# A change to a kernel

A Trainium2 kernel in raw Bass. Each change is traced through the code before it is run; then its result is given, and at the end why.

## The inputs

From the reference program:

~~~python
D_MODEL = 2048
BATCH = 1
SEQ = 256
DEPTH = 1
MEM_LEN = 256
N_BRANCH = 4
MIX_WIDTH = D_MODEL // 4
NSA_HEAD_DIM = 64
NSA_HEADS = MIX_WIDTH // NSA_HEAD_DIM
NSA_KV_GROUPS = 2
NSA_GQA = NSA_HEADS // NSA_KV_GROUPS
NSA_N_BRANCH = 3
NSA_CMP_LEN = 32
NSA_CMP_STRIDE = 16
NSA_SEL_BLOCK = 64
NSA_N_SEL = 16
NSA_WINDOW = 512
NSA_Q_BLOCK = 128
NSA_FORCE_SCORE = 1e6
HGRN_HEAD_DIM = 128
HGRN_HEADS = MIX_WIDTH // HGRN_HEAD_DIM
HGRN_CHUNK = 64
HGRN_F_MIN = 1e-6
POOL_WINDOWS = (2, 4, 8, 16)
POOL_GROUPS = 4
POOL_GROUP_DIM = MIX_WIDTH // POOL_GROUPS
SG_CHUNK = 128
SG_HEADS = 4
SG_HEAD_DIM = MIX_WIDTH // SG_HEADS
X_HEADS = 4
X_HEAD_DIM = 128
X_WIDTH = X_HEADS * X_HEAD_DIM
D_FF = 5632
CONV_WIDTH = 3
LN_EPS = 1e-5
NEG_INF = -1e30
DEEPNORM_ALPHA = (2 * DEPTH) ** 0.25
DEEPNORM_BETA = (8 * DEPTH) ** -0.25
W_IN_COLS = sum(IN_SPLITS)
N_MEM = 256
MLSTM_WIDTH = D_MODEL // 2
MLSTM_HEADS = 4
MLSTM_HEAD_DIM = MLSTM_WIDTH // MLSTM_HEADS
MLSTM_CHUNK = 64
def setup_inputs(seed=0):
    out = dict(first_inputs(seed))
    for name, value in second_inputs(seed + 1).items():
        if name != "x":
            out[name + "_2"] = value
    return out
def setup_inputs(seed=0):
    import zlib
    import numpy as np
    out = dict(_drawn_inputs(seed))
    spreads = {}
    factors = {'nsa_cmp_pos': 2.89,
     'hgrn_norm_g': 6.471,
     'pool_scale': 4.862,
     'sg_ln_g': 8.0,
     'sg_ln_b': 8.0,
     'sg_b': 5.568,
     'mem_ln_g': 8.0,
     'mem_ln_b': 7.231,
     'ffn_conv_b': 8.0,
     'conv_b_2': 8.0,
     'mh_g_2': 8.0,
     'rel_bias_2': 3.138}
    for name, (base, spread) in spreads.items():
        noise = np.random.default_rng([zlib.crc32(name.encode()), seed]).standard_normal(out[name].shape)
        drawn = base * np.exp(spread * noise) if base else spread * noise
        out[name] = jnp.asarray(drawn.astype(out[name].dtype))
    for name, factor in factors.items():
        out[name] = (out[name] * factor).astype(out[name].dtype)
    return out
~~~

## The kernel

This version passes the check below. Parts that the changes do not touch are left out, as marked.

~~~python
import itertools
from contextlib import ExitStack, contextmanager
import numpy as np
import concourse.bass as bass
from concourse import mybir
F32 = mybir.dt.float32
F32R = mybir.dt.float32r
ALU = mybir.AluOpType
ACT = mybir.ActivationFunctionType
AX = mybir.AxisListType.X
P = 128
T = 256
NT = T // P
# ... lines 14 to 57 left out
KV1_COLS, GATE_COLS, SPARSE_GATES = 280, 8, 24
KV1_BLOCK = [("F", 0, P, 0, 0), ("F", P, P, 0, T), ("F", 2 * P, SPARSE_GATES, 0, 2 * T)]
# ... lines 60 to 69 left out
ROW_TILES = 3
ROW_AT, ROW_N = {}, [0] * ROW_TILES
for _t, _name, _r in ROWS:
    ROW_AT[_name] = (_t, ROW_N[_t])
    ROW_N[_t] += _r
# ... lines 75 to 81 left out
    core = np.concatenate([ident, tri, ones], 1)
# ... lines 83 to 104 left out
    at, n = {}, 0
    for k, v in parts.items():
        at[k] = (n, n + v.shape[1])
# ... lines 108 to 112 left out
    def at(self, key, k=1):
        self.n[key] = self.n.get(key, 0) + k
        return self.n[key] + self.off.get(key, 0)
# ... lines 116 to 142 left out
def two_blocks(nc, a, tables, out):
    tab_at, _ = shape_tables()
    ctx = ExitStack()
    with ctx:
        def place(name, at, shape, dt=F32):
# ... lines 148 to 169 left out
        core = place("core", C0, [P, 3 * P])
        pcol = place("pcol", C0 + 3 * P * 4, [P, ROW_TILES, P])
        ident, tri, ones = (core[:, P * j:P * j + P] for j in range(3))
        prow = place("prow", Y1 + 26 * KB, [P, ROW_TILES, P])
# ... lines 174 to 187 left out
        n_gate = place("n_gate", Y1 + 24 * KB, [P, NT, 24])
# ... lines 189 to 192 left out
        n_gt = place("n_gt", Y1 + 16 * KB, [SPARSE_GATES, T])
# ... lines 194 to 278 left out
        ps = ctx.enter_context(nc.psum_tensor("ps", [P, 8 * 512], F32))
        PC = 2048
        PT_ = 3072
        PO = 3584
        TURN_AT = (PT_, PC)
        CROSS_TURN_AT = ((PT_, 0), (1024, 1536))
        FLIP_AT = (PT_, PO, PC)
# ... lines 286 to 299 left out
        block_saved = sem("block_saved")
# ... lines 301 to 308 left out
        operand = sem("operand")
        core_in = sem("core_in")
        params_in = sem("params_in")
        params_turned = sem("params_turned")
# ... lines 313 to 325 left out
        shifted = sem("shifted")
        mapped = sem("mapped")
# ... lines 328 to 369 left out
        OPERANDS = ["turn_params", "nsa", "xa0", "xa1", "gates2", "ml0", "ml1", "di0", "di1"]
# ... lines 371 to 379 left out
        def col(name, c=0, n=1):
            t, r = ROW_AT[name]
            return pcol[:, t, r + c:r + c + n]
# ... lines 383 to 429 left out
        behind_sparse = Shadow("hgrn", "merge", [*narrow_blocks(g_q), *narrow_blocks(g_k), ("T", g_v), ("T", g_g),
                                                 *narrow_blocks(p_c), ("T", s_u), ("T", s_v)] + [("T", None)] * (4 * NB))
        behind_lstm = Shadow("mlstm1", "out2", [*narrow_blocks(l_in[1][0]), *narrow_blocks(l_in[1][1]), ("T", l_in[1][2]), ("T", l_in[1][3]),
                                                *(b for d in d_in for b in (*narrow_blocks(d[0]), *narrow_blocks(d[1]), ("T", d[2])))])
        block = ctx.enter_context(nc.Block())
# ... lines 435 to 592 left out
        def _(act):
# ... lines 594 to 620 left out
            def mapping(*ins):
                act.wait_ge(shifted, w.at("shifted"))
                for n, (dst, src, fn) in enumerate(ins):
                    x = act.activation(dst, src, fn)
                    if n == len(ins) - 1:
                        x.then_inc(mapped, 1)
# ... lines 627 to 674 left out
            def fill(shadow, k):
                hi(min(at_unit[0] + SLOTS, shadow.end) - w.n["unit"])
                while shadow is behind_sparse and gates[0] < (at_unit[0] - BASE["gates"]) // CB:
                    save_gates()
                at_unit[0] = shadow.upto(at_unit[0], k)
# ... lines 680 to 716 left out
            mapping((n_gate[:, :, :], n_gate[:, :, :], ACT.Sigmoid))
            act.wait_ge(block_saved, 5)
# ... lines 719 to 1038 left out
        def _(pe):
# ... lines 1040 to 1131 left out
            def narrow_column(hi=act_h, first_of=None):
                for half in range(2):
                    b = w.at("block")
                    pe.wait_ge(block_saved, b - 2)
                    narrow_products(2, hi, ((w.n["block"] - 1) % 2) * 1024, first_of if half == 0 else None)
            def column(parts=F_BLOCK, units=4, hi=act_h, lo=act_l, first_of=None, chunk=0, last=True, turning=None):
# ... lines 1138 to 1140 left out
                elif w.n["block"] > 2:
                    pe.wait_ge(block_saved, b - 2)
                products(parts, units, hi, lo, ((w.n["block"] - 1) % 2) * 1024, first_of=first_of, chunk=chunk,
                         last=last, turning=turning)
            def gate_columns():
                b = w.at("block")
                pe.wait_ge(block_saved, b - 2)
# ... lines 1148 to 1155 left out
            def fill(shadow, k):
                for unit in range(w.n["unit"], shadow.upto(w.n["unit"], k)):
                    n, u = shadow.place(unit)
                    kind, place = shadow.blocks[n]
                    if u == 0:
                        b = w.at("block")
                        if b - 2 <= FIRST_GATE or shadow is not behind_sparse:
                            pe.wait_ge(block_saved, b - 2)
                        else:
                            pe.wait_ge(gate_done, b - 2 - FIRST_GATE)
                    bank = ((w.n["block"] - 1) % 2) * 1024
                    if kind == "N":
                        narrow_products(u + 1, act_h, bank, begin=u)
                    else:
                        products(T_BLOCK, u + 1, act_h, act_l, bank, begin=u, last=u == CB - 1)
            def saved():
                pe.wait_ge(block_saved, w.now("block"))
            def mm(o, left, right, start, stop):
                return pe.matmul(o, left, right, start=start, stop=stop, skip_group_check=True)
            def turn(o, src, n=P):
                k = src.shape[0]
                return pe.matmul(o, src, ident[0:k, 0:k], start=True, stop=True, is_transpose=True, skip_group_check=True)
            def flip(name, q, bank=None):
                src = mtok if name == "memory" else tok
                pe.wait_ge(normed, w.at("normed", NT))
                if bank is None:
                    bank = 2048 + (q % 2) * 1024
                    if q > 1:
                        pe.wait_ge(piece_ready, pieces(name, q - 1))
                for c in range(CB):
                    for h in range(NT):
                        x = turn(ps[:, bank + c * T + h * P:bank + c * T + h * P + P], src[:, q, h, c * P:c * P + P])
                x.then_inc(flipped, 1)
            def flip_tile(name, i):
                q, h = i % NB, i // NB
                bank = FLIP_AT[i % 3]
                pe.wait_ge(normed, w.at("normed"))
                if i >= 3:
                    pe.wait_ge(piece_ready, pieces(name, i - 2))
                for c in range(CB):
                    x = turn(ps[:, bank + c * P:bank + c * P + P], tok[:, q, h, c * P:c * P + P])
                x.then_inc(flipped, 1)
            def tile_unit(unit, h, hi, lo, bank, chunk, first, last):
                slot = (unit - 1) % SLOTS
                for k in range(CB):
                    for n, (wt, op) in enumerate(((whi, hi), (whi, lo), (wlo, hi))):
                        x = mm(ps[:, bank + h * UNIT:bank + h * UNIT + UNIT], op[:, chunk + k, h * P:h * P + P], wt[:, slot, k, :],
                               first and k + n == 0, last and k == CB - 1 and n == 2)
                return x
            EARLY = ((0,), (1,), (2,), (3,))
            def stay_warm(bank, n):
                for _ in range(n):
                    mm(ps[:, bank:bank + 3 * P], ident, core[:, :], True, True)
            def turn_probs(s, heads, keys, banks=TURN_AT):
                if w.n.get("turned", 0) and banks is TURN_AT:
                    pe.wait_ge(turned_saved, w.now("turned"))
                for kt in range(-(-keys // P)):
                    kn = min(keys, P)
                    w.at("turned")
                    for j in range(heads):
                        o = banks[kt] + j * P
                        x = turn(ps[0:kn, o:o + P], s[:, j, kt * P:kt * P + kn])
                    x.then_inc(turned, 1)
            def probs_kept():
                pe.wait_ge(turned_saved, w.now("turned"))
            def turn_rows(src, blocks, bank=PC):
                pe.wait_ge(left_ready, w.at("left"))
                for j, (o, n, c) in enumerate(blocks):
                    x = turn(ps[:, bank + o:bank + o + P], src[:, n, c * P:c * P + P])
                x.then_inc(result_ready, 1)
            def make_bias(n, bank):
                first, heads = BIAS_HEADS[n]
                pe.wait_ge(small_in, 16 * SMALL["bias"])
                for h in range(heads):
                    x = mm(ps[:, bank + h * 512:bank + h * 512 + SKEW], b_rel[:, first + h:first + h + 1].to_broadcast([REL, P]),
                           b_hot[:, :], True, True)
                x.then_inc(bias_made, 1)
            pe.wait_ge(core_in, 16)
            stay_warm(1024, 2)
            w.at("block")
            halved_products(0, act_h, act_l, "x")
            products(F_BLOCK, 4, act_h, act_l, 0, first_of="x", begin=IN_HALVES)
            column()
            column(KV1_BLOCK, turning=("memory", EARLY))
            narrow_column(alt_h, "memory")
            pe.wait_ge(block_saved, w.now("block") - 2)
            for h in range(NT):
                turn(ps[:, PO + h * SPARSE_GATES:PO + (h + 1) * SPARSE_GATES], n_gt[:, h * P:h * P + P])
            for v in range(2):
                for h in range(NT):
                    x = turn(ps[:, PT_ + v * T + h * P:PT_ + v * T + h * P + P], n_vt[:, v, h * P:h * P + P])
            x.then_inc(result_ready, 1)
            w.at("block")
            pe.wait_ge(params_in, 16 * len(ROWS))
# ... lines 1250 to 1256 stand in the diff
            halves = [slice(64 * g, 64 * g + 64) for g in range(2)]
# ... lines 1258 to 1263 stand in the diff
                           l == 0, l == 31)
            x.then_inc(result_ready, 1)
            fill(behind_sparse, 1)
            pe.wait_ge(left_ready, w.at("left"))
            for g in range(2):
                r = slice(64 * g, 64 * g + 64)
                for qt in range(NT):
                    for br in range(3):
                        n = NCMP if br == 0 else P * (qt + 1)
                        keys = n_kc[r, 0:NCMP] if br == 0 else n_kv[r, br + 1, 0:n]
                        for j in range(4):
                            x = mm(ps[:, PC + j * T:PC + j * T + n], n_q[r, j, qt * P:qt * P + P], keys, True, True)
                        x.then_inc(result_ready, 1)
                        fill(behind_sparse, 2)
                        pe.wait_ge(left_ready, w.at("left"))
                        turn_probs(n_s, 4, n)
                        fill(behind_sparse, 1)
                        probs_kept()
                        for j in range(4):
                            o = ps[64 * (j % 2):64 * (j % 2) + 64, PO + (j // 2) * P:PO + (j // 2) * P + P]
                            for kt in range(-(-n // P)):
                                kn = min(n, P)
                                v = n_vc[0:NCMP, g, :] if br == 0 else n_v[:, br - 1, kt, 64 * g:64 * g + 64]
                                x = mm(o, v, n_pt[0:kn, kt, j * P:j * P + P], br == 0 and j < 2, br == 2 and kt == qt)
                    x.then_inc(result_ready, 1)
            for l in range(-1, 7):
                fill(behind_sparse, 4 if l < 0 else 3)
                pe.wait_ge(left_ready, w.at("left"))
                for h in range(4):
                    for n in range(NT):
                        c = h * T + n * P
                        kk = g_k[:, h, n * P:n * P + P] if l < 0 else g_kh[:, c:c + P]
                        qq = g_q[:, h, n * P:n * P + P] if l < 0 else g_qh[:, c:c + P]
                        x = mm(ps[:, PC + c:PC + c + P], kk, qq, True, True)
                x.then_inc(result_ready, 1)
            fill(behind_sparse, 3)
            pe.wait_ge(left_ready, w.at("left"))
            for h in range(4):
                x = mm(ps[:, PC + h * P:PC + h * P + P], g_kh[:, h * T:h * T + P], g_qh[:, h * T + P:h * T + T], True, True)
            x.then_inc(result_ready, 1)
            fill(behind_sparse, 2)
            pe.wait_ge(left_ready, w.at("left"))
            for n in range(NT):
                for h in range(4):
                    o = ps[:, PC + n * 512 + h * P:PC + n * 512 + h * P + P]
                    x = mm(o, g_a[:, h, n, :], g_v[:, n, h * P:h * P + P], h == 0, n == 0)
                    if n:
                        x = mm(o, g_p[:, h * P:h * P + P], g_v[:, 0, h * P:h * P + P], False, True)
            x.then_inc(result_ready, 1)
            fill(behind_sparse, 3)
            turn_rows(g_t[:, :].rearrange("p (n c) -> p n c", n=NT), [(c * T + n * P, n, c) for c in range(4) for n in range(NT)])
            fill(behind_sparse, 4)
            pe.wait_ge(left_ready, w.at("left"))
            for g in range(4):
                x = mm(ps[:, PC + g * T:PC + g * T + T], p_w[:, g, :], p_b[:, g, :], g % 2 == 0, True)
            x.then_inc(result_ready, 1)
            fill(behind_sparse, 4)
            pe.wait_ge(left_ready, w.at("left"))
            for g in range(4):
                x = turn(ps[:, PC + g * P:PC + g * P + P], s_w[:, g, :])
            x.then_inc(result_ready, 1)
            fill(behind_sparse, 3)
            pe.wait_ge(left_ready, w.at("left"))
            for n in range(NT):
                for g in range(4):
                    o = n * 512 + g * P
                    x = mm(ps[:, PC + o:PC + o + P], s_wt[:, g, :], s_v[:, n, g * P:g * P + P], g == 0, True)
            x.then_inc(result_ready, 1)
            fill(behind_sparse, 4)
            turn_rows(s_o, [(c * T + n * P, n, c) for c in range(4) for n in range(NT)])
            while w.n["unit"] < behind_sparse.end:
                fill(behind_sparse, 4)
            pe.wait_ge(piece_ready, pieces("branches"))
            for n in range(4):
                for cb in range(NB):
                    if n == 3 and cb > 1:
                        flip("mixed", cb - 2)
                    column(T_BLOCK, units=1, hi=alt_h, lo=alt_l, chunk=n * CB)
            flip("mixed", 2)
            def last_column(name, hi, lo):
# ... lines 1344 to 1503 left out
            answers = (PO, 512)
# ... lines 1505 to 1528 left out
            pe.wait_ge(block_saved, b - 2)
# ... lines 1530 to 1537 left out
            for h in range(NT):
                for c in range(3):
                    if h == 0:
                        pe.wait_ge(lo_done, first + c)
                        b = w.at("block")
                        if c < 2:
                            pe.wait_ge(block_saved, b - 2)
# ... lines 1545 to 1561 left out
            pe.wait_ge(block_saved, w.now("block") - 1)
# ... lines 1563 to 1571 left out
            for g in range(2):
# ... lines 1573 to 1578 left out
                for qt in range(NT):
# ... lines 1580 to 1595 left out
                    for j in range(2):
                        for kt in range(qt + 1):
                            x = mm(ps[:, PO + j * T:PO + j * T + T], l_pt[:, kt, j * P:j * P + P],
# ... lines 1599 to 1602 left out
            for g in range(2):
# ... lines 1604 to 1607 left out
                for qt in range(NT):
# ... lines 1609 to 1629 left out
                    for j in range(4):
                        for kt in range(qt + 1):
                            x = mm(ps[:, PO + j * P:PO + j * P + P], v[:, kt, j * P:j * P + P],
# ... lines 1633 to 1644 left out
            for head in range(4):
                b = w.at("block")
                pe.wait_ge(block_saved, b - 2)
# ... lines 1648 to 1652 left out
                pe.wait_ge(block_saved, b - 1)
# ... lines 1654 to 1701 left out
        def _(dve):
# ... lines 1703 to 1729 left out
            def lo_to(unit):
                lo(max(0, unit - w.n.get("rounded", 0)))
            def link(ins):
                ins.then_inc(dve_step, 1)
                dve.wait_ge(dve_step, w.at("step"))
            def tell(name, ins):
                told[0] += 1
                assert after(name) == told[0], name
                ins.then_inc(operand, 1)
                dve.wait_ge(operand, told[0])
            ahead = [0]
            def to_act(ins):
                ins.then_inc(shifted, 1)
                lo_to(ahead[0])
                dve.wait_ge(mapped, w.at("mapped"))
            def before(unit):
                lo_to(unit + SLOTS - 1)
                ahead[0] = unit + SLOTS
# ... lines 1748 to 1752 left out
            def copy(dst, src):
                return dve.tensor_copy(dst, src)
            def tt(dst, x, y, op):
                return dve.tensor_tensor(dst, x, y, op)
            def split(hi, low, src, name=None, piece=False):
                link(copy(hi, src))
# ... lines 1759 to 1762 left out
                elif name:
                    tell(name, x)
# ... lines 1765 to 1776 left out
            def kept(ins):
                ins.then_inc(block_saved, 1)
                dve.wait_ge(block_saved, w.now("block"))
# ... lines 1780 to 1794 left out
            def catch_up(shadow):
                while stored[0] < shadow.complete(at_unit[0]) and shadow.blocks[stored[0]][1] is not None:
# ... lines 1797 to 1799 left out
                    else:
                        kept(copy(dst[:, :, :], two(arrived(4))))
                    stored[0] += 1
            def fill(shadow, k):
                lo_to(at_unit[0])
                catch_up(shadow)
                ahead[0] = min(at_unit[0] + SLOTS, shadow.end)
                lo_to(ahead[0] - 1)
                at_unit[0] = shadow.upto(at_unit[0], k)
            def softmax(s, heads, n, gate=None, floor=False, weight=None, src=None):
# ... lines 1810 to 1814 left out
                to_act(tt(s, src, wide(m, n), ALU.subtract))
# ... lines 1816 to 1847 left out
            def deviation():
                for h in range(NT):
                    link(dve.bn_aggr(mv[:, h, :], bst[:, h, :]))
                to_act(dve.tensor_scalar(rstd[:, :], mv[:, :, 1], EPS, None, ALU.add))
# ... lines 1852 to 1877 left out
            def tile_deviation(h):
                link(dve.bn_aggr(mv[:, h, :], bst[:, h, :]))
                to_act(dve.tensor_scalar(rstd[:, h:h + 1], mv[:, h, 1:2], EPS, None, ALU.add))
                link(dve.reciprocal(rstd[:, h:h + 1], rstd[:, h:h + 1]))
            def tile_normal(name, h, which):
                for q in which:
                    c, x = slice(q * UNIT, (q + 1) * UNIT), tok[:, q, h, :]
                    dve.scalar_tensor_tensor(x, x, mv[:, h, 0:1], gain_t[name][:, c], ALU.subtract, ALU.mult).then_inc(dve_step, 1)
                    w.at("step")
                for n, q in enumerate(which):
                    c, x = slice(q * UNIT, (q + 1) * UNIT), tok[:, q, h, :]
                    dve.wait_ge(dve_step, w.now("step") - len(which) + 1 + n)
                    dve.scalar_tensor_tensor(x, x, rstd[:, h:h + 1], bias_t[name][:, c], ALU.mult, ALU.add).then_inc(normed, 1)
            def tile_low(name, hi, dst, i):
                q, h = i % NB, i // NB
                bank = FLIP_AT[i % 3]
                c, t = slice(CB * q, CB * q + CB), slice(h * P, h * P + P)
                dve.wait_ge(high_ready, w.at("high"))
                tt(dst[:, c, t], four(ps[:, bank:bank + UNIT]), hi[:, c, t].bitcast(F32), ALU.subtract).then_inc(piece_ready, 1)
                assert w.at("piece") == pieces(name, i + 1)
            def second_tile(name, unit):
                ahead[0] = 0
                tile_deviation(1)
                tile_low(name, act_h, act_l, 2)
                tile_normal(name, 1, (0, 1))
                tile_low(name, act_h, act_l, 3)
                tile_low(name, act_h, act_l, 4)
                lo_to(unit)
                lo_to(unit + 1)
                tile_low(name, act_h, act_l, 5)
                tile_normal(name, 1, (2,))
                lo_to(unit + 2)
                tile_low(name, act_h, act_l, 6)
                tile_normal(name, 1, (3,))
                lo_to(unit + 3)
                tile_low(name, act_h, act_l, 7)
            low_of("x", act_h, act_l, res, 0)
            lo_first()
            for q in range(1, NB):
                low_of("x", act_h, act_l, res, q)
                lo_first() if q < IN_HALVES else lo_by_pairs(1)
            for q in range(NB):
                lo_to(5 + q)
                if q == 2:
                    kept(dve.tensor_scalar(n_q[:, :, :], four(arrived(4)), 0.125, None, ALU.mult))
                dve.wait_ge(memory_in[q], 16)
                statistics(mtok, q)
            deviation()
            dve.wait_ge(gains_in, gains_loaded("memory"))
            normal("memory", mtok, 0, normed)
            lo_to(9)
            normal("memory", mtok, 1, normed)
            lo_to(10)
            normal("memory", mtok, 2, normed)
            low("memory", alt_h, alt_l, 0)
            lo_to(11)
            normal("memory", mtok, 3, normed)
            low("memory", alt_h, alt_l, 1)
            x = arrived(4)
            link(copy(n_kv[:, 0:3, :], x[:, 0:768].rearrange("p (s t) -> p s t", s=3)))
            kept(copy(n_vt[:, 0, :], x[:, 768:1024]))
            lo_to(12)
            low("memory", alt_h, alt_l, 2)
            lo_to(13)
            low("memory", alt_h, alt_l, 3)
            lo_to(15)
            x = arrived(4)
            link(copy(n_kv[:, 3, :], x[:, 0:256]))
            link(copy(n_vt[:, 1, :], x[:, 256:512]))
            kept(copy(n_gt[:, :], x[0:SPARSE_GATES, 512:768]))
            lo_to(18)
            key_halves = scaled_keys(m_k, 128 ** -0.5)
            next(key_halves)
            dve.wait_ge(pos_in, 32)
            for kv in range(2):
                for half in range(2):
                    src = n_kv[:, kv, 16 * half:16 * half + 240].rearrange("p (c l) -> p l c", l=16)
                    x = tt(n_win[:, kv, 16 * half:16 * half + 16, :], src,
                           n_pos[:, kv, 16 * half:16 * half + 16].unsqueeze(2).to_broadcast([P, 16, NCMP]), ALU.add)
                    to_pe(x) if kv + half == 2 else link(x)
            lo_to(19)
            for _ in key_halves:
# ... lines 1960 to 1973 stand in the diff
            from_pe()
            for g in range(2):
                link(copy(n_kc[64 * g:64 * g + 64, 0:NCMP], ps[64 * g:64 * g + 64, PC + 512 * g:PC + 512 * g + NCMP]))
            to_pe(copy(n_vc[0:NCMP, :, :], ps[0:NCMP, PT_:PT_ + 1024].rearrange("p (g e) -> p g e", g=2)[:, :, 0:64]))
            dve.wait_ge(keys_out, 16)
            dve.wait_ge(memory_low_out, 16)
            dve.wait_ge(small_in, 16 * SMALL["nsa"])
            for g in range(2):
                for qt in range(NT):
                    for br in range(3):
                        n = NCMP if br == 0 else P * (qt + 1)
                        dist = n_tab[:, 2 * P + 16 * qt:2 * P + 16 * qt + n] if br == 0 else n_tab[:, 2 * P - n:2 * P]
                        fill(behind_sparse, 3)
                        from_pe()
                        for j in range(4):
                            slope = 2.0 ** -(4 * g + j + 1)
                            link(dve.scalar_tensor_tensor(n_s[:, j, 0:n], dist, -slope, ps[:, PC + j * T:PC + j * T + n],
                                                          ALU.mult, ALU.add))
                        o = 12 * g + br
                        softmax(n_s[:, :, 0:n], 4, n, gate=n_gate[:, qt, o:o + 10:3], floor=br == 0)
                    from_pe()
                    o = two(ps[:, PO:PO + 256])
                    x = copy(mixed_in[:, 2 * g:2 * g + 2, qt * P:qt * P + P], o)
                    tell("nsa", x) if g + qt == 2 else link(x)
            catch_up(behind_sparse)
            assert stored[0] == FIRST_GATE - 6
            lb, e = col("lb", 0, 4), st[:, 0:4]
            to_act(tt(e, lb, lb, ALU.subtract))
            link(dve.reciprocal(st[:, 4:8], e))
            link(tt(e, e, st[:, 4:8], ALU.mult))
            link(tt(st[:, 8:12], e, e, ALU.subtract))
            link(dve.tensor_scalar(st[:, 12:16], st[:, 8:12], -1.0, 1.0, ALU.mult, ALU.add))
            fill(behind_sparse, 4)
            to_act(copy(g_k[:, :, :], g_k[:, :, :]))
            for h in range(4):
                link(dve.tensor_scalar(g_k[:, h, :], g_k[:, h, :], st[:, 12 + h:13 + h], st[:, 8 + h:9 + h],
                                       ALU.mult, ALU.add))
            to_act(dve.tensor_scalar(g_k[:, :, :], g_k[:, :, :], 1e-6, None, ALU.max))
            link(dve.tensor_scalar(g_k[:, :, :], g_k[:, :, :], -1.0, 1.0, ALU.mult, ALU.add))
            link(copy(g_qh[:, :], g_q[:, :, :].rearrange("p h t -> p (h t)")))
            lo_to(at_unit[0] + 1)
            to_pe(copy(g_kh[:, :], g_k[:, :, :].rearrange("p h t -> p (h t)")))
            q = g_q[:, :, :].rearrange("p h t -> p (h t)")
            k = g_k[:, :, :].rearrange("p h t -> p (h t)")
            acc = g_a[:, :, :, :].rearrange("p h n t -> p (h n) t")
            blocks8 = ps[:, PC:PC + 1024].rearrange("p (b t) -> p b t", b=8)
            dve.wait_ge(small_in, 16 * SMALL["hgrn"])
            from_pe()
            link(tt(acc, blocks8, over(ident, 8), ALU.mult))
            for l in range(8):
                h = 1 << l
                def halves(x):
                    return x.rearrange("p (m two h) -> p m two h", two=2, h=h)
                pv, ev = halves(g_p[:, :]), halves(g_t[:, :])
                last = pv[:, :, 0, h - 1:h].to_broadcast([P, 512 // h, h])
                fill(behind_sparse, 3)
                to_act(tt(ev[:, :, 0, :], last, pv[:, :, 0, :], ALU.subtract))
                link(tt(halves(g_qh[:, :])[:, :, 1, :], halves(q)[:, :, 1, :], ev[:, :, 1, :], ALU.mult))
                to_pe(tt(halves(g_kh[:, :])[:, :, 0, :], halves(k)[:, :, 0, :], ev[:, :, 0, :], ALU.mult))
                if l < 7:
                    link(tt(pv[:, :, 1, :], pv[:, :, 1, :], last, ALU.add))
                    from_pe()
                    t8 = g_t[:, :].rearrange("p (b t) -> p b t", b=8)
                    link(tt(t8, blocks8, over(g_mask[:, l, :], 8), ALU.mult))
                    link(tt(acc, acc, t8, ALU.add))
                else:
                    from_pe()
                    to_pe(copy(g_p[:, 0:512], ps[:, PC:PC + 512]))
            fill(behind_sparse, 2)
            fill(behind_sparse, 3)
            from_pe()
            x8 = g_t[:, :].rearrange("p (b t) -> p b t", b=8)
            to_act(copy(st[:, 16:17], st[:, 12:13]))
            link(dve.tensor_reduce(st[:, 0:8], x8, AX, ALU.add))
            to_act(dve.tensor_scalar(st[:, 0:8], st[:, 0:8], 1.0 / P, EPS, ALU.mult, ALU.add))
            link(dve.reciprocal(st[:, 0:8], st[:, 0:8]))
            link(tt(x8, blocks8, wide(st[:, 0:8], P), ALU.mult))
            o2 = two(g_t[:, :])
            to_act(tt(o2, o2, over(g_norm[:, :], NT), ALU.mult))
            to_pe(tt(o2, o2, g_g[:, :, :], ALU.mult))
# ... lines 2054 to 2058 left out
            for g in range(4):
# ... lines 2060 to 2062 left out
                link(copy(dst[:, g:4, 0:h], src[:, g:4, 0:h]))
                src = dst
            link(copy(p_b[:, 0, :], p_a[:, 0, :]))
            link(copy(p_b[:, 2, :], p_a[:, 2, :]))
# ... lines 2067 to 2075 left out
            to_act(copy(st[:, 16:17], s_v[:, 0, 0:1]))
            to_act(copy(st[:, 16:17], s_v[:, 0, 0:1]))
# ... lines 2078 to 2080 left out
            to_act(dve.tensor_scalar(st[:, 32:34], st[:, 41:44:2], EPS, None, ALU.add))
# ... lines 2082 to 2103 left out
            dve.sem_inc(block_saved, 4 * NB)
            w.at("block", 4 * NB)
            w.at("unit", BASE["merge"] - BASE["gates"])
            for n in range(4):
                for cb in range(NB):
# ... lines 2109 to 2115 left out
                    dve.sem_inc(gate_used, 1)
# ... lines 2117 to 2158 left out
            def block0_taps():
# ... lines 2160 to 2168 left out
                dve.sem_inc(conv_done, 1)
# ... lines 2170 to 2188 left out
            def ffn(layer):
                ring = BASE[IN[layer]]
                assert w.n["rounded"] == ring + 4
                dve.sem_inc(silu_used, 1)
# ... lines 2193 to 2212 left out
                dve.sem_inc(block0_hidden, 1)
# ... lines 2214 to 2277 left out
            ahead[0] = 0
# ... lines 2279 to 2300 left out
            def below_top(t):
                tt(x_s[t][:, :, :], scores[t], wide(top[t], T), ALU.subtract).then_inc(shifted, 1)
            def shares(t):
                dve.wait_ge(mapped, w.at("mapped"))
# ... lines 2305 to 2317 left out
            copy(x_v[:, 0, :], ps[:, PC:PC + UNIT]).then_inc(values_kept, 1)
            dve.wait_ge(unit_done, w.at("unit", 4))
            copy(x_v[:, 1, :], ps[:, PC + UNIT:PC + 2 * UNIT]).then_inc(values_kept, 1)
            for qt in range(NT):
                from_pe()
                o = (PO, 512)[qt]
# ... lines 2324 to 2333 left out
            ahead[0] = 0
# ... lines 2335 to 2341 left out
            dve.sem_inc(conv_done, 1)
# ... lines 2343 to 2361 left out
            ahead[0] = BASE["gates2"] + 3
            norm("x3", tok, act_h, act_l, (0, 0, 0, BASE["gates2"] + 4))
            def gates():
# ... lines 2365 to 2370 left out
                to_act(tt(l_e[:, :, :], l_e[:, :, :], f, ALU.min))
                to_act(dve.tensor_scalar(l_e[:, :, :], l_e[:, :, :], 1.0, None, ALU.add))
                link(dve.tensor_scalar(l_lf[:, :, :], f, 0.0, None, ALU.min))
                to_pe(tt(l_lf[:, :, :], l_lf[:, :, :], l_e[:, :, :], ALU.subtract))
            def sums():
                from_pe()
                link(copy(l_cum[:, :, :], ps[:, PC:PC + 8].rearrange("p (n h) -> p n h", n=2)))
                tell("gates2", tt(l_i[:, :, :], l_gate[:, :, 0:4], l_cum[:, :, :], ALU.subtract))
            for n, dst in enumerate(l_in[0]):
                before(w.now("unit") + 4)
                kept(copy(dst[:, :, :], (four if dst.shape[1] == 4 else two)(arrived(4))))
                if n == 0:
                    kept(copy(l_gt[:, :], arrived(1)[0:GATE_COLS, 0:T]))
# ... lines 2384 to 2389 left out
            def convolved(g, part):
# ... lines 2391 to 2397 left out
                for j, s in ((2, 1), (1, 2), (0, 3)):
                    for c in range(4):
                        y = dve.scalar_tensor_tensor(l_a[:, c, s:T], x[:, c, 0:T - s], tap(j, c), l_a[:, c, s:T],
                                                     ALU.mult, ALU.add)
                        if j == 0 and c == 3:
                            to_act(y)
# ... lines 2404 to 2406 left out
            for g in range(2):
# ... lines 2408 to 2412 left out
                ahead[0] = at_unit[0] + 1
                to_pe(dve.tensor_scalar(k[:, :, :], k[:, :, :], 1.0 / 16, None, ALU.mult))
                to_act(copy(st[:, 16:17], ident[:, 0:1]))
                for qt in range(NT):
# ... lines 2417 to 2427 left out
                    to_act(tt(l_s[:, :, 0:n], l_s[:, :, 0:n], wide(m, n), ALU.subtract))
# ... lines 2429 to 2438 left out
                    link(copy(l_h[:, :], ps[:, PO:PO + 512]))
# ... lines 2440 to 2442 left out
                    to_act(dve.tensor_scalar(st[:, 32:34], st[:, 41:44:2], EPS, None, ALU.add))
# ... lines 2444 to 2450 left out
                    if qt:
                        lo_to(at_unit[0] + 2)
                        if g == 0:
                            ahead[0] = 0
# ... lines 2455 to 2458 left out
                    x = copy(mixed_in[:, 4 * g:4 * g + 4, qt * P:qt * P + P], four(ps[:, PT_:PT_ + 512]))
                    tell(f"ml{g}", x) if qt else link(x)
# ... lines 2461 to 2473 left out
            for g in range(2):
# ... lines 2475 to 2480 left out
                for qt in range(NT):
# ... lines 2482 to 2486 left out
                    else:
                        ahead[0] = 0
# ... lines 2489 to 2505 left out
                    o = four(ps[:, PO:PO + 512])
# ... lines 2507 to 2509 left out
                    else:
                        x = copy(mixed_in[:, 8:12, qt * P:qt * P + P], o)
                        tell("di0", x) if qt else link(x)
# ... lines 2513 to 2522 left out
            ahead[0] = 0
# ... lines 2524 to 2531 left out
            def values_queries(pieces_ready=0):
                lo_to(w.now("unit") + 4 + 3)
                kept(copy(x_v[:, :, :], two(arrived(4))))
# ... lines 2535 to 2544 left out
            for head in range(4):
# ... lines 2546 to 2552 left out
                if head < 3:
                    link(copy(x2_o[:, 4 * head:4 * head + 4, :], four(ps[:, PC:PC + 1024])))
# ... lines 2555 to 2562 left out
            ahead[0] = 0
# ... lines 2564 to 2576 left out
            ahead[0] = 0
            for h in range(NT):
# ... lines 2579 to 2587 left out
                to_act(dve.tensor_scalar(rstd[:, h:h + 1], mv[:, h, 1:2], EPS, None, ALU.add))
# ... lines 2589 to 2632 left out
~~~

## The check

Each version is built for the chip and then run in the instruction-level simulator with its race detector on. The run must end, and the outputs must be finite and agree with the reference within bounds. A version can fail by a data race, a semaphore race, a deadlock, NaN or inf, wrong values, a read of memory that it has not written, or a refusal by the build. The simulator fills memory that was never written with NaN and refuses most reads of bytes that still belong to an earlier tile.

## Change 1, to the kernel above

~~~diff
--- before.py
+++ after.py
@@ -1250,7 +1250,7 @@
             for t in range(ROW_TILES):
                 x = turn(ps[:, PC + t * P:PC + t * P + ROW_N[t]], prow[0:ROW_N[t], t, :])
             x.then_inc(params_turned, 1)
-            fill(behind_sparse, 2)
+            fill(behind_sparse, 1)
             pe.wait_ge(operand, after("turn_params"))
             pe.wait_ge(small_in, 16 * SMALL["nsa"])
             pe.wait_ge(left_ready, w.at("left"))
@@ -1258,6 +1258,7 @@
             for l in range(32):
                 for g, r in enumerate(halves):
                     mm(ps[r, PC + 512 * g:PC + 512 * g + NCMP], n_w[r, 0, l, :], n_win[r, 0, l, :], l == 0, l == 31)
+            fill(behind_sparse, 1)
             for l in range(32):
                 for g, r in enumerate(halves):
                     x = mm(ps[0:NCMP, PT_ + 512 * g:PT_ + 512 * g + 64], n_win[r, 1, l, :], n_w[r, 1, l, :],
@@ -1960,14 +1961,14 @@
                 pass
             from_pe()
             link(copy(n_v[:, :, :, :].rearrange("p v n e -> p (v n e)"), ps[:, PT_:PT_ + 2 * T]))
+            dve.wait_ge(params_turned, 1)
+            for t in range(ROW_TILES):
+                x = copy(pcol[:, t, 0:ROW_N[t]], ps[:, PC + t * P:PC + t * P + ROW_N[t]])
+                tell("turn_params", x) if t == ROW_TILES - 1 else link(x)
             ahead[0] = 20
             to_act(copy(n_gate[:, :, :].rearrange("p n c -> p (n c)"), ps[:, PO:PO + NT * SPARSE_GATES]))
             dve.sem_inc(block_saved, 1)
             w.at("block")
-            dve.wait_ge(params_turned, 1)
-            for t in range(ROW_TILES):
-                x = copy(pcol[:, t, 0:ROW_N[t]], ps[:, PC + t * P:PC + t * P + ROW_N[t]])
-                tell("turn_params", x) if t == ROW_TILES - 1 else link(x)
             fill(behind_sparse, 2)
             dve.wait_ge(memory_high_out, 16 * NB)
             fill(behind_sparse, 1)
~~~

### Trace

1. Diff, in order. Hunk 1 (PE): the fill after `params_turned` drops from 2 units to 1. Hunk 2 (PE): one unit is filled between the key products (PC, PC+512) and the value products (PT_, PT_+512). Hunk 3 (DVE): the wait on `params_turned`, the `pcol` copies and `tell("turn_params")` move ahead of `ahead[0] = 20`, the `n_gate` copy out of PO and `dve.sem_inc(block_saved, 1)`.

2. PSUM places: banks are 512 fp32 columns. PC=2048 is bank 4, PC+512 is bank 5, PT_=3072 is bank 6, PO=3584 is bank 7. PT_+512 equals PO.

3. Could hunk 3 deadlock? PE issues the row turns after the `result_ready` turn, waiting `params_in`. Before `params_turned` it needs neither unit 20 nor the sixth `block_saved`. The DVE wait of 1 is therefore met, provided the parameter loads do not depend on the moved increment; their issuing lines are left out. `turn_params` heads OPERANDS, and no other `tell` is crossed, so `after(name) == told[0]` holds. Order on `shifted` and `mapped` is unchanged.

4. Which units are filled? Three full columns take units 1-12, and the two narrow halves (`narrow_products(2, ...)`) take 13-16. The first shadow units are 17 and 18. DVE ran `lo_to(18)` and `lo_to(19)` before `from_pe()`, so both are rounded already. Neither waits for the later `lo_to(20)`.

5. Does the new fill position starve weight slots? `ahead[0] = 20` matches 16 + SLOTS with SLOTS = 4. DVE's fill of 2 reaches `lo_to(19)`; its fill of 1 sets ahead to 22 and calls `lo_to(21)`. Slot reuse for 21 needs unit 17, which PE still runs before the operand wait. Unit 18 needs only the key loop before it, and that loop waits on an operand told earlier, `small_in` and a `left_ready` raised by the `n_win` add. No cycle shows.

6. Are the key products safe over the parameter rows? PE writes PC at l=0 after `pe.wait_ge(operand, after("turn_params"))`. The DVE `link`s each earlier copy, and the last one carries the operand increment. Bank 4 is read out before it is overwritten, so this closes.

7. What now guards bank 7? DVE reads `ps[:, PO:PO + NT * SPARSE_GATES]`, columns 3584-3631. For g=1, l=0, PE writes `ps[0:NCMP, PT_ + 512:PT_ + 576]`, columns 3584-3647, on partitions 0..NCMP-1. They overlap. Previously the gate copy was followed by a `mapped` wait, then `tell`, so PE's operand wait covered that read. Now `tell` precedes the gate copy, and the operand value says nothing about it.

8. Does another PE wait supply the order? `left_ready` at its first value comes from the `n_win` add, earlier than the gate copy. `small_in` is a DMA semaphore. The candidate is `block_saved`, whose sixth increment is the `sem_inc` after the gate copy. Blocks so far: first, second, KV1, two narrow halves, and the bare `w.at("block")`, six in all. The assertion `stored[0] == FIRST_GATE - 6` agrees.

9. First fill: unit 17 has u=0 and b=7, so PE waits `block_saved` ≥ 5. The five saves are n_q, n_vt, n_gt and two narrow halves, all ahead of the sixth. Second fill: would unit 18 open block 8 and wait for 6? `behind_sparse` begins with `*narrow_blocks(g_q)`. A narrow block takes two units, as `narrow_products(2, hi, ...)` for one block number shows, and 17 is u=0, so 18 is u=1. The branch `if u == 0` is skipped, giving no `block_saved` wait. The body of `narrow_products` is left out, but its u=1 unit was rounded in step 4.

10. Do the 64 key matmuls and unit 18 give enough distance? They give time only. The Trainium skill describes the engines as independent processors that synchronize only through semaphores, so distance on PE orders nothing on DVE. Its PSUM page also makes a TensorE write and a VectorE read in one bank and quadrant a collision. Bank 6 is different: `n_v` was read through a `link` before `tell`, so the g=0 value product is ordered.

11. Remaining places: DVE's `from_pe()` before the `n_kc` copy still waits on the value products' increment, and both key groups precede that. `n_vc` reading is unchanged.

12. Weighing: deadlock and counter faults close on the printed lines. The ordering of the DVE gate read at PO against PE's g=1 value product was carried by the operand wait and is lost, with no replacement in the fill. The forecast is a data race on PSUM bank 7, which a race detector should report even if the timing happens to spare the values.

Verdict before the run: it fails with a data race (chance of passing: 8 in 100).

### Result

The version failed with a data race.

~~~text
PsumBankConflict: PSUM bank conflict (core 0): PE WRITE(ps) and the earlier DVE READ(ps) both use PSUM bank 7, partitions 0-31, and nothing orders them: the earlier instruction is DVE instruction #82 and engine PE is only synchronized with DVE instructions through #81.
Prior Instruction I-20076 : DVE TensorCopy wait:S[operand]>=1 out=[dt.float32@n_gate_83_set:[[48, 128], [1, 48]]] in=[dt.float32@ps_set+3584:[[4096, 128], [1, 48]]]  update:S[shifted]++1
Current Instruction I-4996 :  PE Matmult out=[dt.float32@ps_set+3584:[[4096, 15], [1, 64]]] in=[dt.float32@n_w_94_set+264192:[[4096, 64], [1, 64]], dt.float32@n_win_81_set+61920:[[960, 64], [1, 15]]] start_tensor_calc=True stop_tensor_calc=False tile_size=(64, 32) tile_position=(64, 0) 
~~~

## Trying a fix

Step 7 found it: DVE #82 is the `n_gate` copy from column 3584 (`PO`), and the conflicting Matmult is the g=1, l=0 value product. PE's `operand` wait reaches only #81. PE must wait for the sixth `block_saved`; waiting before the value products keeps the reordering.

~~~diff
--- before.py
+++ after.py
@@ -1260,4 +1260,5 @@
                     mm(ps[r, PC + 512 * g:PC + 512 * g + NCMP], n_w[r, 0, l, :], n_win[r, 0, l, :], l == 0, l == 31)
             fill(behind_sparse, 1)
+            pe.wait_ge(block_saved, w.now("block") - 1)
             for l in range(32):
                 for g, r in enumerate(halves):
~~~

Unit 17 opened block 7 and unit 18 stays in it, so the new wait asks for 6. DVE posts that increment after the gate copy and its `mapped` wait, which closes the bank 7 conflict. The risk is deadlock, but `lo_to(20)` likely needs only slots freed by units up to 16, and nothing printed before the increment needs a value product. Unit 19 already waits for the same count. Chance of passing: 91 in 100.

The patched version passed the check.

The run confirms that waiting for the sixth `block_saved` removes the conflict and does not deadlock; the patched version was not run on a chip. It cures the fault and keeps the split fill and the early parameter copies. The new wait also stands before the g=0, l=0 product, which does not touch bank 7, but the next matmul is the g=1, l=0 product that needs it. The increment that it awaits also comes after `lo_to(20)` and the `mapped` wait, which is more than the read needs. So the forecast's "must" was too strict: a wait for another increment ordered after the gate read, such as the gate copy's own on `shifted`, would order the two as well. The forecast guessed at `lo_to`, whose rounding lines are left out.

## Why change 1 failed

The rule comes from the message and the Trainium skill's PSUM page: two engines on one bank and quadrant need an order. A semaphore proves only work ordered before its increment. Before the change, the gate copy and its `mapped` wait preceded the tell, so the operand wait covered the read. The missing order is real on a chip, where overlap would raise `PSUM_COLLISION`; the matmuls in between guarantee nothing (not run).

The trace in hindsight. The forecast before the first run was right, by the cause the message names. Step 7 decided it, and steps 8 to 10 closed the substitutes. Recounted, 12 + 4 = 16 units precede the shadow, unit 17 opens block 7 with a wait for 5, and unit 18 waits for no new block.

Step 9's naming of two saves as narrow halves rests on left-out lines, and step 8's agreement rests on the unprinted value of `FIRST_GATE`. Step 3 left the parameter loads open; the failing run got past the parameter turns. Had unit 18 opened a block, its wait for the sixth save would have ordered the read, so the conflict bears out step 9. The patched version's pass bears out that this save, the candidate of step 8, supplies the order once PE waits for it.

To carry over. When a semaphore increment is moved ahead of a PSUM access on the same engine, list every access that the waiting engine makes to that bank and quadrant after its wait, and check that some remaining wait still orders the two. Matmuls placed in between add time, not order.
